# A change to a kernel

A Trainium2 kernel in Tile. Each change is traced through the code before it is run; then its result is given, and at the end why.

## The inputs

From the reference program:

~~~python
D_MODEL = 1024
BATCH = 1
SEQ = 512
DEPTH = 1
ATTN_GROUPS = ((128, 1), (512, 4), (2048, 16))
N_ATTN_GROUPS = len(ATTN_GROUPS)
HEADS_PER_GROUP = 6
ATTN_HEADS = N_ATTN_GROUPS * HEADS_PER_GROUP
HEAD_DIM = 64
ATTN_WIDTH = ATTN_HEADS * HEAD_DIM
ATTN_OUT_WIDTH = HEADS_PER_GROUP * HEAD_DIM
REL_BUCKETS = 32
REL_MAX_DISTANCE = 2048
POOL_WINDOWS = (2, 4, 8, 16)
POOL_WIDTH = D_MODEL
POOL_GROUP = POOL_WIDTH // len(POOL_WINDOWS)
SSD_INNER = D_MODEL
SSD_HEAD_DIM = 64
SSD_HEADS = SSD_INNER // SSD_HEAD_DIM
SSD_GROUPS = 2
SSD_STATE = 128
SSD_CONV = 4
SSD_CHUNK = 128
SSD_XBC = SSD_INNER + 2 * SSD_GROUPS * SSD_STATE
D_FF = 2816
FFN_CONV = 3
N_BRANCH = 3
NORM_EPS = 1e-6
IN_SPLIT_SIZES = (ATTN_WIDTH, ATTN_WIDTH, ATTN_WIDTH, POOL_WIDTH, SSD_INNER, SSD_XBC, SSD_HEADS, N_BRANCH * D_MODEL)
IN_WIDTH = sum(IN_SPLIT_SIZES)
kernel_name = "hybrid_gated_dilattn_pool_ssd_trunk"
~~~

The reference program's inputs, by name, type and shape:

~~~text
x: float32 [1, 512, 1024]
rel_bias: float32 [32, 18]
ln1_g: float32 [1, 1024]
w_in: float32 [1, 1024, 10128]
b_gate: float32 [1, 3072]
w_a: float32 [1, 384, 1024]
pool_w: float32 [1, 4, 256, 256]
pool_scale: float32 [1, 1024]
w_b: float32 [1, 1024, 1024]
ssd_conv_w: float32 [1, 4, 1536]
ssd_conv_b: float32 [1, 1536]
ssd_dt_bias: float32 [1, 16]
ssd_a_log: float32 [1, 16]
ssd_d: float32 [1, 16]
ssd_norm_w: float32 [1, 1024]
w_c: float32 [1, 1024, 1024]
w_o: float32 [1, 1024, 1024]
ln2_g: float32 [1, 1024]
ffn_w_up: float32 [1, 1024, 5632]
ffn_conv_w: float32 [1, 3, 5632]
ffn_conv_b: float32 [1, 5632]
ffn_w_down: float32 [1, 2816, 1024]
final_g: float32 [1024]
~~~

## The kernel

This version passes the check below. Parts that the changes do not touch are left out, as marked.

~~~python
import math
from contextlib import ExitStack
import numpy as np
import concourse.bass as bass
import concourse.tile as tile
from concourse import mybir
from concourse._compat import with_exitstack
F32 = mybir.dt.float32
F32R = mybir.dt.float32r
AF = mybir.ActivationFunctionType
OP = mybir.AluOpType
AX = mybir.AxisListType
P = 128
S = 512
D = 1024
KD = D // P
EPS = 1e-6
HEADS = 6
DH = 64
AW = 1152
GROUPS = ((128, 1), (512, 4), (2048, 16))
BUCKETS = 32
MAXDIST = 2048
NEG = -1e30
SH = 16
DFF = 2816
KF = DFF // P
C_Q, C_K, C_V = 0, AW, 2 * AW
C_POOL = 3 * AW
C_Z = C_POOL + D
C_XBC = C_Z + D
C_DT = C_XBC + 1536
C_GATE = C_DT + SH
R_OFF = (0, 384, 640)
R_LEN = (384, 256, 256)
R_ALL = 896
STEPS = (1, 1, 4)
def _bucket(dist):
    half = BUCKETS // 2
    if dist < half:
        return dist
    large = half + int(math.log(dist / half) / math.log(MAXDIST / half) * (BUCKETS - half))
    return min(large, BUCKETS - 1)
def _constants():
    eye = np.eye(P, dtype=np.float32)
    flip = np.ascontiguousarray(eye[::-1])
    tri = np.triu(np.ones((P, P), np.float32))
    hot = np.zeros((BUCKETS + 1, R_ALL), np.float32)
    for (window, dil), off, n, zero, step in zip(GROUPS, R_OFF, R_LEN, (255, 127, 127), STEPS):
        for j in range(n):
            rel = (zero - j) // step
            if (zero - j) % step == 0 and 0 <= rel <= window // dil:
                hot[_bucket(rel * dil), off + j] = 1.0
            else:
                hot[BUCKETS, off + j] = NEG
    ramp = np.ones((4, 16), np.float32)
    for g in range(4):
        w = 2 << g
        for t in range(w):
            ramp[g, t] = w / (t + 1.0)
    return {"c_eye": eye, "c_flip": flip, "c_tri": tri, "c_hot": hot, "c_ramp": ramp}
class Job:
    def __init__(self, parts, k, c, body):
        self.parts, self.k, self.c, self.body = parts, k, c, body
        self.raw = self.split = None
@with_exitstack
def trunk(ctx: ExitStack, tc, out, x, rel_bias, ln1_g, w_in, b_gate, w_a, pool_w, pool_scale, w_b,
          ssd_conv_w, ssd_conv_b, ssd_dt_bias, ssd_a_log, ssd_d, ssd_norm_w, w_c, w_o, ln2_g,
          ffn_w_up, ffn_conv_w, ffn_conv_b, ffn_w_down, final_g, c_eye, c_flip, c_tri, c_hot, c_ramp):
    nc = tc.nc
    act, dve, pool, pe, sp = nc.scalar, nc.vector, nc.gpsimd, nc.tensor, nc.sync
    x, w_in, w_a, w_b, w_c, w_o = x[0], w_in[0], w_a[0], w_b[0], w_c[0], w_o[0]
    w_up, w_down = ffn_w_up[0], ffn_w_down[0]
    out = out[0]
    cpool = ctx.enter_context(tc.tile_pool(name="const", bufs=1))
    rows = ctx.enter_context(tc.tile_pool(name="rows", bufs=1))
    wraw = ctx.enter_context(tc.tile_pool(name="wraw", bufs=2))
    wspl = ctx.enter_context(tc.tile_pool(name="wspl", bufs=2))
    upool = ctx.enter_context(tc.tile_pool(name="upool", bufs=1))
    big = ctx.enter_context(tc.tile_pool(name="big", bufs=NBIG))
    alp = ctx.enter_context(tc.tile_pool(name="alp", bufs=3))
    tiny = ctx.enter_context(tc.tile_pool(name="tiny", bufs=8))
    psum = ctx.enter_context(tc.tile_pool(name="psum", bufs=4, space=bass.MemoryType.PSUM))
    dram = ctx.enter_context(tc.tile_pool(name="dram", bufs=1, space=bass.MemoryType.DRAM))
    if ORDERED:
        ctx.enter_context(tc.manual_schedule(engines=ORDERED))
    def T(name, dt=F32, shape=(P, S)):
        return big.tile(list(shape), dt, name=name, tag="t")
    def A(name):
        return alp.tile([P, S], F32, name=name, tag="al")
    def MM(name):
        return psum.tile([P, S], F32, name=name, tag="mm")
    def SM(name):
        return psum.tile([P, S], F32, name=name, tag="sm")
    def small(name, shape, dt=F32):
        return tiny.tile(list(shape), dt, name=name, tag="tiny")
    eye = cpool.tile([P, P], F32, name="eye")
    tri = cpool.tile([P, P], F32, name="tri")
    ones = cpool.tile([P, P], F32, name="ones")
    waiting, running = [], []
    def step():
        for it in list(running):
            try:
                next(it)
            except StopIteration:
                running.remove(it)
        if waiting:
            it = waiting.pop(0)
            running.append(it)
            try:
                next(it)
            except StopIteration:
                running.remove(it)
    def finish():
        while waiting or running:
            step()
    def fetch(job):
        raw = job.raw = wraw.tile([P, job.k, job.c], F32, name="raw", tag="raw")
        at = 0
        for src in job.parts:
            n = src.shape[-1]
            sp.dma_start(raw[:, :, at:at + n], src)
            at += n
    def split(job, cuts=1):
        k, c = job.k, job.c
        h = wspl.tile([P, k, c], F32R, name="wh", tag="wh")
        l = wspl.tile([P, k, c], F32R, name="wl", tag="wl")
        w = c // cuts
        for i in range(cuts):
            o = slice(i * w, (i + 1) * w)
            act.copy(h[:, :, o], job.raw[:, :, o])
            dve.tensor_sub(l[:, :, o], job.raw[:, :, o], h[:, :, o].bitcast(F32))
        job.split = h, l
    def wsrc(w, k0, k1, c0, c1):
        return w[k0 * P:k1 * P, c0:c1].rearrange("(k p) c -> p k c", p=P)
    def mm3(ps, wh, wl, xh, xl, ks, first=True, last=True, flip=False):
        n, total = 0, 3 * len(ks)
        for a, b in ((wh, xh), (wh, xl), (wl, xh)):
            for k in ks:
                l, r = (b(k), a(k)) if flip else (a(k), b(k))
                pe.matmul(ps, l, r, start=first and n == 0, stop=last and n == total - 1)
                n += 1
    def chunk_a(ps, ws, j, xh, xl, ks, lo=0, hi=S, k0=0):
        wh, wl = ws
        mm3(ps[:, lo:hi], lambda k: wh[:, k0 + k, j * P:(j + 1) * P],
            lambda k: wl[:, k0 + k, j * P:(j + 1) * P],
            lambda k: xh(k)[:, lo:hi], lambda k: xl(k)[:, lo:hi], ks)
    def jobs_a(w, c0, count, xh, xl, nk, evac, width=256):
        per = width // P
        for i in range(0, count, per):
            def body(ws, i=i):
                for j in range(per):
                    ps = MM("pa")
                    chunk_a(ps, ws, j, xh, xl, range(nk))
                    evac(i + j, ps)
                    step()
            yield Job([wsrc(w, 0, nk, c0 + i * P, c0 + i * P + width)], nk, width, body)
    def jobs_b(parts_of, c, xh, xl, nk, evac, kstep=4, mk=None, blocks=range(4), tail=0):
        acc = {}
        starts = list(range(0, nk, kstep))
        held = []
        def use(k0, k1, ws, tb):
            wh, wl = ws
            mm3(acc[tb][:, :c], lambda k: wh[:, k - k0, :], lambda k: wl[:, k - k0, :],
                lambda k: xh(k, tb), lambda k: xl(k, tb), range(k0, k1),
                k0 == 0, k1 == nk, flip=True)
        for n, k0 in enumerate(starts):
            k1 = min(nk, k0 + kstep)
            def body(ws, n=n, k0=k0, k1=k1):
                if n == 0:
                    for tb in blocks:
                        acc[tb] = (mk or MM)("pb")
                late = n >= len(starts) - tail
                if late:
                    held.append((k0, k1, ws))
                if late and n < len(starts) - 1:
                    return
                for tb in blocks:
                    for a in (held if late else [(k0, k1, ws)]):
                        use(*a, tb)
                    if k1 == nk:
                        evac(tb, acc[tb])
                    step()
            yield Job(parts_of(k0, k1), k1 - k0, c, body)
    def rstd_of(ss, cols, n):
        sq, v, r, t, r2 = (small(nme, [P, cols]) for nme in ("sq", "v", "r", "rt", "r2"))
        dve.tensor_scalar(v, ss, 1.0 / n, EPS, OP.mult, OP.add)
        act.activation(sq, v, AF.Sqrt)
        dve.reciprocal(r, sq)
        if cols == 1:
            dve.scalar_tensor_tensor(t, r, v, r, OP.mult, OP.mult)
        else:
            dve.tensor_mul(t, r, r)
            dve.tensor_mul(t, t, v)
        dve.tensor_scalar(t, t, -0.5, 1.5, OP.mult, OP.add)
        dve.tensor_mul(r2, t, r)
        return r2
    def squares(eng, src, ss):
        junk = T("junk")
        if eng is act:
            act.activation(junk, src, AF.Square, accum_out=ss)
        else:
            dve.scalar_tensor_tensor(junk, src, 1.0, src, OP.mult, OP.mult, accum_out=ss)
    def grow(src):
        g = rows.tile([P, D], F32, name="grow", tag="grow")
        sp.dma_start(g, src.partition_broadcast(P))
        return g
    def norm_to_T(halves, g, uh, ul, tb):
        ss = small("ss", [P, 2])
        squares(act, halves[0], ss[:, 0:1])
        squares(dve, halves[1], ss[:, 1:2])
        xg = T("xg")
        pool.tensor_tensor(xg, halves[1], g[:, S:], OP.mult)
        s1 = small("s1", [P, 1])
        dve.tensor_tensor(s1, ss[:, 0:1], ss[:, 1:2], OP.add)
        r = rstd_of(s1, 1, D)
        us = [T("u0"), T("u1")]
        dve.scalar_tensor_tensor(us[0], halves[0], r, g[:, :S], OP.mult, OP.mult)
        act.mul(us[1], xg, r)
        yield
        for h in range(2):
            ps = SM("uT")
            for j in range(4):
                pe.transpose(ps[:, j * P:(j + 1) * P], us[h][:, j * P:(j + 1) * P], eye)
            pv = ps.rearrange("p (j t) -> p j t", j=4)
            hh = uh[:, 4 * h:4 * h + 4, tb * P:(tb + 1) * P]
            act.copy(hh, pv)
            dve.tensor_sub(ul[:, 4 * h:4 * h + 4, tb * P:(tb + 1) * P], pv, hh.bitcast(F32))
    uh = upool.tile([P, KD, S], F32R, name="uh", tag="uh")
    ul = upool.tile([P, KD, S], F32R, name="ul", tag="ul")
    def uhk(k):
        return uh[:, k, :]
    def ulk(k):
        return ul[:, k, :]
    def columns(specs, name):
        total = sum(n for _, n in specs)
        r = T(name + "r")
        c = cpool.tile([P, total], F32, name=name)
        at, offs = 0, []
        for src, n in specs:
            sp.dma_start(r[at:at + n, :P], src)
            offs.append(at)
            at += n
        def turn():
            ps = SM(name + "p")
            pe.transpose(ps[:, :total], r[:total, :P], eye[:total, :total])
            dve.tensor_copy(c, ps[:, :total])
        return c, offs, turn
    bias = []
    def bias_rows():
# ... lines 251 to 254 left out
        rd = dram.tile([HEADS, R_ALL], F32, name="rdram")
        dve.memset(relb[:, :18], 1.0)
        sp.dma_start(relb[:BUCKETS, :18], rel_bias)
        sp.dma_start(hot[0][:BUCKETS + 1, :S], c_hot[:, :S])
        sp.dma_start(hot[1][:BUCKETS + 1, :R_ALL - S], c_hot[:, S:])
        sp.dma_start(fl[:, :P], c_flip)
        yield
        def part(tiles, lo, n):
            i = lo // S
            return tiles[i][:, lo - i * S:lo - i * S + n]
        ps_r = [SM("psr0"), SM("psr1")]
        for g, (off, n) in enumerate(zip(R_OFF, R_LEN)):
            lo = off
            while lo < off + n:
                m = min(off + n, (lo // S + 1) * S) - lo
                pe.matmul(part(ps_r, lo, m)[:HEADS], relb[:BUCKETS + 1, 6 * g:6 * g + 6],
                          part(hot, lo, m)[:BUCKETS + 1], start=True, stop=True)
                lo += m
        for i in range(2):
            m = (S, R_ALL - S)[i]
            dve.tensor_copy(rv[i][:HEADS, :m], ps_r[i][:HEADS, :m])
            sp.dma_start(rd[:, i * S:i * S + m], rv[i][:HEADS, :m])
        for i in range(6):
            b = T(f"b{i}")
            spans = ((0, 256, 0),) if i < 3 else ((1, P, 0), (2, P, 256))
            for g, width, at in spans:
                src = bass.AP(tensor=rd.tensor, offset=rd.offset + R_OFF[g] + 2 * (i % 3) * R_ALL,
                              ap=[[1, P], [R_ALL, 2], [1, width]])
# ... lines 283 to 291 left out
    def bias_of(g, h):
        if g == 0:
            return bias[h // 2][:, (h % 2) * 256:(h % 2) * 256 + 256]
        o = 256 * (g - 1) + (h % 2) * P
        return bias[3 + h // 2][:, o:o + P]
    def perm(ap, g):
        return ap if g == 0 else ap.rearrange("p (j r) -> p r j", r=4)
    def grouped(ap, g):
        return ap if g == 0 else ap.rearrange("p (r j) -> p r j", r=4)
    def vstat(u, k, g, b):
        return u[:, k, b * P:(b + 1) * P] if g == 0 else u[:, k, b:S:4]
    dtr = cpool.tile([P, 4, SH], F32, name="dtr")
    V, QK, OT, NM, LS = {}, {}, {}, {}, {}
    def v_jobs(g):
        extra = SH if g == 0 else 0
        def parts(k0, k1):
            c = C_V + 384 * g
            r = [wsrc(w_in, k0, k1, c, c + 384)]
            if extra:
                r.append(wsrc(w_in, k0, k1, C_DT, C_DT + SH))
            return r
        def evac(tb, ps):
            t = T(f"v{g}")
            (act.copy if tb % 2 else dve.tensor_copy)(t[:, :384], ps[:, :384])
            if extra:
                dve.tensor_copy(dtr[:, tb, :], ps[:, 384:400])
            V[g, tb] = t
        return jobs_b(parts, 384 + extra, lambda k, tb: vstat(uh, k, g, tb),
                      lambda k, tb: vstat(ul, k, g, tb), KD, evac)
    def qk_jobs(g):
        for i in range(3):
            def body(ws, i=i):
                for j, which in enumerate("qk"):
                    ps = MM("pqk")
                    chunk_a(ps, ws, j, uhk, ulk, range(KD))
                    t = T(f"{which}{g}")
                    if which == "q":
                        act.mul(grouped(t, g), perm(ps, g), 0.125)
                    else:
                        dve.tensor_copy(grouped(t, g), perm(ps, g))
                    QK[which, g, i] = t
                    step()
            cq, ck = C_Q + 384 * g + i * P, C_K + 384 * g + i * P
            yield Job([wsrc(w_in, 0, KD, cq, cq + P), wsrc(w_in, 0, KD, ck, ck + P)], KD, 256, body)
    def attend(g):
        nm = cpool.tile([P, 4, HEADS], F32, name=f"nm{g}")
        ls = cpool.tile([P, 4, HEADS], F32, name=f"ls{g}")
        if g == 0:
            banks = [[(1, 0, 2), (2, 1, 2)], [(3, 2, 2), (0, 0, 1)]]
        else:
            banks = [[(n, n, 1) for n in range(4)]]
        outs = {}
        def item(h, nb, bank):
            c, pb = h // 2, DH * (h % 2)
            q, k = QK["q", g, c], QK["k", g, c]
            b = bias_of(g, h)
            ps = SM("ps")
            off, spans = 0, []
            for n, kb, w in bank:
                pe.matmul(ps[:, off:off + w * P], q[pb:pb + DH, n * P:(n + 1) * P],
                          k[pb:pb + DH, kb * P:(kb + w) * P], start=True, stop=True)
                spans.append((n, kb, w, off))
                off += w * P
            total = off
            sb, pr = T("sb"), T("pr")
            if g == 0 and total == 384:
                dve.tensor_tensor(sb[:, :256], ps[:, :256], b, OP.add)
                dve.tensor_tensor(sb[:, 256:384], ps[:, 256:384], b[:, P:], OP.add)
                for n, kb, w, off in spans:
                    dve.tensor_reduce(nm[:, n, h:h + 1], sb[:, off:off + w * P],
                                      AX.X, OP.max, negate=True)
            else:
                n = len(bank)
                dve.tensor_tensor(sb.rearrange("p (n c) -> p n c", n=n),
                                  ps.rearrange("p (n c) -> p n c", n=n),
                                  b.unsqueeze(1).to_broadcast([P, n, S // n]), OP.add)
                n0 = bank[0][0]
                dve.tensor_reduce(nm[:, n0:n0 + n, h], sb.rearrange("p (n c) -> p n c", n=n),
                                  AX.X, OP.max, negate=True)
            for n, kb, w, off in spans:
                act.activation(pr[:, off:off + w * P], sb[:, off:off + w * P], AF.Exp,
                               bias=nm[:, n, h:h + 1], accum_out=ls[:, n, h:h + 1])
            yield
            yield
            pt = SM("pt")
            for o in range(0, total, P):
                pe.transpose(pt[:, o:o + P], pr[:, o:o + P], eye)
            prt = T("prt")
            (act.copy if h % 2 else dve.tensor_copy)(prt[:, :total], pt[:, :total])
            yield
            if c not in outs:
                outs[c] = SM("po")
            po = outs[c]
            for n, kb, w, off in spans:
                for i in range(w):
                    pe.matmul(po[pb:pb + DH, n * P:(n + 1) * P],
                              V[g, kb + i][:, h * DH:(h + 1) * DH],
                              prt[:, off + i * P:off + (i + 1) * P], start=i == 0, stop=i == w - 1)
            if h % 2 and nb == len(banks) - 1:
                o = T(f"o{g}")
                (act.copy if c % 2 else dve.tensor_copy)(perm(o, g), grouped(po, g))
                OT[g, c] = o
        def stats():
            for src, store, nme in ((nm, NM, "nmT"), (ls, LS, "lsT")):
                ps = SM("pst")
                for n in range(4):
                    pe.transpose(ps[:HEADS, n * P:(n + 1) * P], src[:, n, :], eye)
                t = T(nme)
                dve.tensor_copy(perm(t[:HEADS], g), grouped(ps[:HEADS], g))
                store[g] = t
            return
            yield
        for h in range(HEADS):
            for nb, bank in enumerate(banks):
                waiting.append(item(h, nb, bank))
        waiting.append(stats())
    AO = []
    def combine():
# ... lines 410 to 426 left out
        wd = dram.tile([3, HEADS, S], F32, name="wd")
# ... lines 428 to 446 left out
    def split_o(c):
        ah, al = T("ah", F32R), T("al", F32R)
        act.copy(ah, OT[0, c])
        dve.tensor_sub(al, OT[0, c], ah.bitcast(F32))
        AO.append((ah, al))
    ramp = cpool.tile([P, 4, 16], F32, name="ramp")
    DP, YB = {}, {}
    def pool_evac(m, ps):
        g = m // 2
        w = 2 << g
        u = T("pu")
        act.copy(u, ps)
        cur, sh = u, 1
        while sh < w:
            nxt = T("psw")
            pool.tensor_tensor(nxt[:, sh:], cur[:, sh:], cur[:, :S - sh], OP.add)
            pool.tensor_copy(nxt[:, :sh], cur[:, :sh])
            cur, sh = nxt, sh * 2
        pool.tensor_tensor(cur[:, :w], cur[:, :w], ramp[:, g, :w], OP.mult)
        def later():
            yield
            d = T("pd")
            dve.scalar_tensor_tensor(d, cur, 1.0 / w, u, OP.mult, OP.subtract)
            dh, dl = T("pdh", F32R), T("pdl", F32R)
            act.copy(dh, d)
            dve.tensor_sub(dl, d, dh.bitcast(F32))
            DP[m] = (dh, dl)
        running.append(later())
    def pool_out_job():
        def body(ws):
            for m in range(8):
                g, j = m // 2, m % 2
                ps = MM("ppw")
                chunk_a(ps, ws, j, lambda k: DP[2 * g + k][0], lambda k: DP[2 * g + k][1], range(2),
                        k0=2 * g)
                yh, yl = T("ybh", F32R), T("ybl", F32R)
                sc = col[:, o_ps + m:o_ps + m + 1]
                act.mul(yh, ps, sc)
                dve.scalar_tensor_tensor(yl, ps, sc, yh.bitcast(F32), OP.mult, OP.subtract)
                YB[m] = (yh, yl)
                if m % 4 == 3:
                    step()
        yield Job([pool_w[0].rearrange("g (k p) d -> p (g k) d", p=P)], 8, 256, body)
    XS, YT, Y = {}, {}, {}
    def xbc_evac(m, ps):
        t = T("xcv")
        act.activation(t, ps, AF.Identity, bias=col[:, o_cb + m:o_cb + m + 1],
                       scale=col[:, o_cw + 36 + m:o_cw + 36 + m + 1])
        for k in range(3):
            sh = 3 - k
            dve.scalar_tensor_tensor(t[:, sh:], ps[:, :S - sh],
                                     col[:, o_cw + 12 * k + m:o_cw + 12 * k + m + 1],
                                     t[:, sh:], OP.mult, OP.add)
        XS[m] = t
    n16 = 4 * SH
    cst = {}
    def ssd_prep():
        f = lambda nme: cst.setdefault(nme, cpool.tile([P, n16], F32, name=nme))
        b16 = cst["b16"] = cpool.tile([P, 3, SH], F32, name="b16")
        for i, src in enumerate((ssd_dt_bias, ssd_a_log, ssd_d)):
            sp.dma_start(b16[:, i, :], src[0].partition_broadcast(P))
        yield
        v4 = lambda t: t.rearrange("p (a b) -> p a b", a=4)
        bc = lambda i: b16[:, i, :].unsqueeze(1).to_broadcast([P, 4, SH])
        xx, t, u, s, zz, dtv, a = (f(nme) for nme in ("dtx", "dtt", "dtu", "dts", "dtz", "dtv", "dta"))
        dve.tensor_tensor(v4(xx), dtr, bc(0), OP.add)
        dve.scalar_tensor_tensor(t, xx, -1.0, xx, OP.mult, OP.max)
        act.activation(t, t, AF.Exp, scale=-1.0)
        act.activation(b16[:, 1, :], b16[:, 1, :], AF.Exp)
        yield
        dve.tensor_scalar(u, t, 2.0, None, OP.add)
        dve.reciprocal(u, u)
        dve.tensor_mul(s, t, u)
        dve.tensor_mul(zz, s, s)
        dve.tensor_scalar(u, zz, 2.0 / 17, 2.0 / 15, OP.mult, OP.add)
        for d in (13, 11, 9, 7, 5, 3, 1):
            dve.tensor_mul(u, u, zz)
            dve.tensor_scalar(u, u, 2.0 / d, None, OP.add)
        dve.tensor_mul(u, u, s)
        dve.scalar_tensor_tensor(dtv, xx, 0.0, u, OP.max, OP.add)
        dve.scalar_tensor_tensor(v4(a), v4(dtv), -1.0, bc(1), OP.mult, OP.mult)
        yield
        ps = SM("pcs")
        pe.matmul(ps[:, :n16], tri, a, start=True, stop=True)
        pe.matmul(ps[:, n16:2 * n16], ones, a, start=True, stop=True)
        acs, tot, dec, ea = (f(nme) for nme in ("acs", "tot", "dec", "ea"))
        dve.tensor_copy(acs, ps[:, :n16])
        dve.tensor_copy(tot, ps[:, n16:2 * n16])
        dve.tensor_tensor(dec, tot, acs, OP.subtract)
        act.activation(dec, dec, AF.Exp)
        act.activation(tot, tot, AF.Exp)
        act.activation(ea, acs, AF.Exp)
        yield
        pt = SM("pact")
        for c in range(4):
            pe.transpose(pt[:SH, c * P:(c + 1) * P], acs[:, c * SH:(c + 1) * SH], eye)
        at = T("acst")
        dve.tensor_copy(at[:SH], pt[:SH])
        ad = cst["ad"] = dram.tile([SH, S], F32, name="ad")
        sp.dma_start(ad, at[:SH])
    def hb(t, c, h0, n=8):
        return t[:, c * SH + h0:c * SH + h0 + n].unsqueeze(2).to_broadcast([P, n, DH])
    def h3(t):
        return t.rearrange("p (h d) -> p h d", h=8)
    btok, prev = {}, {}
    def btok_item(gi):
        ps = SM("pbt")
        for c in range(4):
            pe.transpose(ps[:, c * P:(c + 1) * P], XS[8 + gi][:, c * P:(c + 1) * P], eye)
        t = btok[gi] = T("btok")
        act.copy(t, ps)
        return
        yield
    def ssd_item(c, gi):
# ... lines 561 to 568 left out
        ps = SM("pxs")
        for j in range(4):
            pe.transpose(ps[:, j * P:(j + 1) * P], XS[4 * gi + j][:, cs], eye)
        xc, y = T("xc"), T("y")
        dve.tensor_tensor(h3(xc), h3(ps), hb(dtv, c, 8 * gi), OP.mult)
        dve.tensor_tensor(h3(y), h3(ps), b16[:, 2, 8 * gi:8 * gi + 8].unsqueeze(2)
                          .to_broadcast([P, 8, DH]), OP.mult)
        Y[c, gi] = y
        pcb = SM("pcb")
        pe.matmul(pcb[:, :P], XS[8 + gi][:, cs], XS[10 + gi][:, cs], start=True, stop=True)
        cbt = T("cbt", F32, (P, P))
        dve.tensor_tensor(cbt, pcb[:, :P], tri, OP.mult)
        if c < 3:
            xd = T("xd")
            pool.tensor_tensor(h3(xd), h3(xc), hb(dec, c, 8 * gi), OP.mult)
        yield
        for q in range(2):
            a3 = als[q].rearrange("p (h l) -> p h l", h=4)
            for j in range(4):
                i = c * SH + 8 * gi + 4 * q + j
                dve.tensor_scalar(a3[:, j, :], a3[:, j, :], acs[:, i:i + 1], 0.0, OP.subtract, OP.min)
            act.activation(als[q], als[q], AF.Exp)
            eng = pool if q else dve
            eng.tensor_tensor(a3, a3, cbt.unsqueeze(1).to_broadcast([P, 4, P]), OP.mult)
        if c and c < 3:
            nw = T("st")
            pool.tensor_tensor(h3(nw), h3(prev[gi]), hb(tot, c, 8 * gi), OP.mult)
        yield
        yield
        py = SM("py")
        for q in range(2):
            for j in range(4):
                o = (4 * q + j) * DH
                pe.matmul(py[:, o:o + DH], als[q][:, j * P:(j + 1) * P], xc[:, o:o + DH],
                          start=True, stop=True)
        if c:
            po = SM("pyo")
            pe.matmul(po, XS[10 + gi][:, cs], prev[gi], start=True, stop=True)
            t = T("yo")
            dve.tensor_tensor(h3(t), h3(po), hb(ea, c, 8 * gi), OP.mult)
        dve.tensor_tensor(y, y, py, OP.add)
        if c:
            pool.tensor_tensor(y, y, t, OP.add)
# ... lines 612 to 620 left out
    def ssd_start():
        for m in range(12):
            act.activation(XS[m], XS[m], AF.Silu)
        for gi in range(2):
            waiting.append(btok_item(gi))
        for c in range(4):
            for gi in range(2):
                waiting.append(ssd_item(c, gi))
                waiting.append(iter(()))
    ssg = cpool.tile([P, 8], F32, name="ssg")
    def z_jobs(gi):
        def evac(tb, ps):
            t = T("zs")
            act.activation(t, ps, AF.Silu)
            y = Y[tb, gi]
            dve.tensor_tensor(y, y, t, OP.mult)
            squares(act, y, ssg[:, 4 * gi + tb:4 * gi + tb + 1])
        return jobs_b(lambda k0, k1: [wsrc(w_in, k0, k1, C_Z + S * gi, C_Z + S * gi + S)], S,
                      lambda k, tb: uh[:, k, tb * P:(tb + 1) * P],
                      lambda k, tb: ul[:, k, tb * P:(tb + 1) * P], KD, evac)
# ... lines 641 to 643 left out
        for tb in range(4):
# ... lines 645 to 658 left out
    MG, MH, SG = {}, {}, {}
    def gate_jobs(b, lo=0, hi=8):
        def evac(m, ps):
            s = SG[b, lo + m] = T("sg")
            o = o_bg + 8 * b + lo + m
            act.activation(s, ps, AF.Sigmoid, bias=col[:, o:o + 1])
        return jobs_a(w_in, C_GATE + b * D + lo * P, hi - lo, uhk, ulk, KD, evac)
    def branch_jobs(b, w, parts, nk, last=False):
        def evac(m, ps):
            s = SG[b, m]
            dve.tensor_tensor(s, s, ps, OP.mult)
            if m not in MG:
                MG[m] = s
                return
            (dve if last else pool).tensor_tensor(MG[m], MG[m], s, OP.add)
            if last:
                h, l = T("mgh", F32R), T("mgl", F32R)
                act.copy(h, MG[m])
                dve.tensor_sub(l, MG[m], h.bitcast(F32))
                MH[m] = (h, l)
        return jobs_a(w, 0, 8, lambda k: parts[k][0], lambda k: parts[k][1], nk, evac,
                      width=256 if nk > 4 else 512)
    X1 = {}
    nxt = {}
    def load_x1():
        nxt["g2"] = grow(ln2_g[0])
        for tb in range(4):
            for h in range(2):
                t = X1[tb, h] = T("x1")
                sp.dma_start(t, x[tb * P:(tb + 1) * P, h * S:(h + 1) * S])
    def wo_jobs(pair, h):
        def evac(tb, ps):
            t = X1[tb, h]
            dve.tensor_tensor(t, t, ps, OP.add)
            if h:
                if "uh" not in nxt:
                    nxt["uh"] = upool.tile([P, KD, S], F32R, name="uh2", tag="uh")
                    nxt["ul"] = upool.tile([P, KD, S], F32R, name="ul2", tag="ul")
                running.append(norm_to_T([X1[tb, 0], X1[tb, 1]], nxt["g2"], nxt["uh"], nxt["ul"], tb))
        return jobs_b(lambda k0, k1: [wsrc(w_o, k0, k1, h * S, h * S + S)], S,
                      lambda k, tb: MH[k][0][:, tb * P:(tb + 1) * P],
                      lambda k, tb: MH[k][1][:, tb * P:(tb + 1) * P], KD, evac,
                      blocks=(2 * pair, 2 * pair + 1))
    ACTS = {}
    ff = {}
    def ff_cols():
        ff["c0"], (ff["w0"],), t0 = columns([
            (ffn_conv_w[0].rearrange("k (c p) -> (k c) p", p=P)[0:128], 128)], "fcol0")
        ff["c1"], (ff["w1"], ff["b"]), t1 = columns([
            (ffn_conv_w[0].rearrange("k (c p) -> (k c) p", p=P)[128:132], 4),
            (ffn_conv_b[0].rearrange("(c p) -> c p", p=P), 44)], "fcol1")
        def turn():
            yield
            yield
            t0()
            t1()
        running.append(turn())
    def fw(k, m):
        i = 44 * k + m
        return ff["c0"][:, i:i + 1] if i < 128 else ff["c1"][:, i - 128:i - 127]
    HC = {}
    def up_evac(m, ps):
        t = HC[m] = T("hc")
        act.activation(t, ps, AF.Identity, bias=ff["c1"][:, ff["b"] + m:ff["b"] + m + 1], scale=fw(2, m))
        for k in range(2):
            sh = 2 - k
            dve.scalar_tensor_tensor(t[:, sh:], ps[:, :S - sh], fw(k, m), t[:, sh:], OP.mult, OP.add)
        if m < KF:
            act.activation(t, t, AF.Silu)
            return
        a = HC[m - KF]
        pool.tensor_tensor(a, a, t, OP.mult)
        def later():
            yield
            h, l = T("fh", F32R), T("fl", F32R)
            act.copy(h, a)
            dve.tensor_sub(l, a, h.bitcast(F32))
            ACTS[m - KF] = (h, l)
        running.append(later())
    def up_jobs():
        held = []
        for p in range(KF // 2):
            for half in range(2):
                def body(ws, p=p, half=half):
                    uh2, ul2 = nxt["uh"], nxt["ul"]
                    xh, xl = (lambda k: uh2[:, k, :]), (lambda k: ul2[:, k, :])
                    if p == 0:
                        for j in range(2):
                            ps = MM("pu")
                            chunk_a(ps, ws, j, xh, xl, range(KD), 0, 256)
                            held.append((ws, j, ps, KF * half + j))
                            step()
                        if half == 0:
                            return
                        for ws_, j, ps, m in held:
                            chunk_a(ps, ws_, j, xh, xl, range(KD), 256, S)
                            up_evac(m, ps)
                            step()
                        return
                    for j in range(2):
                        ps = MM("pu")
                        chunk_a(ps, ws, j, xh, xl, range(KD))
                        up_evac(KF * half + 2 * p + j, ps)
                        step()
                c = half * DFF + p * 256
                yield Job([wsrc(w_up, 0, KD, c, c + 256)], KD, 256, body)
    fin = {}
    def down_jobs(h):
        def evac(tb, ps):
            gf = fin["g"]
            t = X1[tb, h]
            dve.tensor_tensor(t, t, ps, OP.add)
            if h == 0:
                ss = fin[tb] = cpool.tile([P, 2], F32, name=f"fss{tb}")
                squares(act, t, ss[:, 0:1])
                pool.tensor_tensor(t, t, gf[:, :S], OP.mult)
                return
            ss = fin[tb]
            squares(act, t, ss[:, 1:2])
            s1 = small("s1", [P, 1])
            dve.tensor_tensor(s1, ss[:, 0:1], ss[:, 1:2], OP.add)
            r = rstd_of(s1, 1, D)
            dve.scalar_tensor_tensor(t, t, r, gf[:, S:], OP.mult, OP.mult)
            act.mul(X1[tb, 0], X1[tb, 0], r)
            for i in (1, 0):
                sp.dma_start(out[tb * P:(tb + 1) * P, i * S:(i + 1) * S], X1[tb, i])
        return jobs_b(lambda k0, k1: [wsrc(w_down, k0, k1, h * S, h * S + S)], S,
                      lambda k, tb: ACTS[k][0][:, tb * P:(tb + 1) * P],
                      lambda k, tb: ACTS[k][1][:, tb * P:(tb + 1) * P], KF, evac,
                      mk=(MM, SM)[h], tail=2 if h else 0)
    class Call:
        def __init__(self, fn):
            self.fn = fn
    def program():
        yield from jobs_a(w_in, C_POOL, 8, uhk, ulk, KD, pool_evac)
        yield Call(lambda: waiting.append(bias_rows()))
        yield from gate_jobs(1)
        yield from pool_out_job()
        yield from branch_jobs(1, w_b, YB, 8)
        for g in range(3):
            yield from v_jobs(g)
            yield from qk_jobs(g)
            yield Call(lambda g=g: attend(g))
            if g == 0:
                yield Call(lambda: waiting.insert(0, ssd_prep()))
        yield Call(lambda: waiting.append(combine()))
        yield from jobs_a(w_in, C_XBC, 12, uhk, ulk, KD, xbc_evac)
        yield Call(ssd_start)
        yield from gate_jobs(0)
        yield from branch_jobs(0, w_a, AO, 3)
        yield Call(lambda: cst.setdefault("norm_w", grow(ssd_norm_w[0])))
        yield from gate_jobs(2, 0, 4)
        yield from z_jobs(0)
        yield from z_jobs(1)
        yield Call(lambda: waiting.extend([y_norm(0), y_norm(1)]))
        yield from gate_jobs(2, 4, 8)
        yield Call(finish)
        yield from branch_jobs(2, w_c, YT, 8, last=True)
        yield Call(load_x1)
        for pair in range(2):
            for h in range(2):
                yield from wo_jobs(pair, h)
            if pair == 0:
                yield Call(ff_cols)
        yield from up_jobs()
        yield Call(lambda: fin.setdefault("g", grow(final_g)))
        yield Call(finish)
        yield from down_jobs(0)
        yield from down_jobs(1)
    jobs = list(program())
    weights = [j for j in jobs if isinstance(j, Job)]
    xin, warm = {}, small("warm", [P, 1])
    dve.memset(warm, 1.0)
    act.activation(warm, warm, AF.Sqrt)
    for tb in range(4):
        for h in range(2):
            t = xin[tb, h] = T("xin")
            sp.dma_start(t, x[tb * P:(tb + 1) * P, h * S:(h + 1) * S])
        if tb == 0:
            g1 = grow(ln1_g[0])
            sp.dma_start(eye, c_eye)
        if tb in (1, 3):
            fetch(weights[tb // 2])
    sp.dma_start(tri, c_tri)
    sp.dma_start(ramp, c_ramp.partition_broadcast(P))
    col, (o_cw, o_cb, o_bg, o_ps), turn = columns([
        (ssd_conv_w[0].rearrange("k (c p) -> (k c) p", p=P), 48),
        (ssd_conv_b[0].rearrange("(c p) -> c p", p=P), 12),
        (b_gate[0].rearrange("(c p) -> c p", p=P), 24),
        (pool_scale[0].rearrange("(c p) -> c p", p=P), 8)], "col")
    dve.memset(ones, 1.0)
    blocks = [norm_to_T([xin[tb, 0], xin[tb, 1]], g1, uh, ul, tb) for tb in range(4)]
    def go(tb):
        next(blocks[tb], None)
    first = []
    def begin(n, lo, hi):
        for j in range(2):
            if lo == 0:
                first.append(MM("pa"))
            chunk_a(first[2 * n + j], weights[n].split, j, uhk, ulk, range(KD), lo, hi)
            if hi == S:
                pool_evac(2 * n + j, first[2 * n + j])
                step()
    go(0), go(0), go(1)
    split(weights[0], 2)
    go(1)
    go(2)
    begin(0, 0, 256)
    go(2), go(3)
    split(weights[1])
    go(3)
    begin(1, 0, 256)
    turn()
    fetch(weights[2])
    fetch(weights[3])
    begin(0, 256, S)
    split(weights[2])
    begin(1, 256, S)
    n = 0
    for job in jobs:
        if not isinstance(job, Job):
            job.fn()
            continue
        if n >= 2:
            if n + 1 < len(weights) and weights[n + 1].split is None:
                split(weights[n + 1])
            if n + 2 < len(weights) and weights[n + 2].raw is None:
                fetch(weights[n + 2])
            if n + 3 < len(weights) and weights[n + 3].raw is None:
                fetch(weights[n + 3])
            job.body(job.split)
        n += 1
    finish()
from concourse.engine_type import EngineType
ORDERED = {EngineType.PE, EngineType.Activation, EngineType.DVE, EngineType.Pool}
NBIG = 55
_INS = ['x', 'rel_bias', 'ln1_g', 'w_in', 'b_gate', 'w_a', 'pool_w', 'pool_scale', 'w_b',
        'ssd_conv_w', 'ssd_conv_b', 'ssd_dt_bias', 'ssd_a_log', 'ssd_d', 'ssd_norm_w', 'w_c',
        'w_o', 'ln2_g', 'ffn_w_up', 'ffn_conv_w', 'ffn_conv_b', 'ffn_w_down', 'final_g']
def kernel(**inputs):
    import concourse.bacc as _bacc
    from concourse.bass_utils import run_bass_kernel_spmd as _run
    nc = _bacc.Bacc("TRN2", target_bir_lowering=False, num_devices=1, dynamic_dma_scratch_size=1024)
    arrays, args = {}, {}
    def put(name, a):
        a = np.ascontiguousarray(a)
        arrays[f"in_{name}_dram"] = a
        args[name] = nc.dram_tensor(f"in_{name}_dram", a.shape, mybir.dt.from_np(a.dtype),
                                    kind="ExternalInput").ap()
# ... lines 908 to 911 left out
    o = nc.dram_tensor("out_0_dram", (1, S, D), F32, kind="ExternalOutput").ap()
# ... lines 913 to 917 left out
~~~

## The check

Each version is built for the chip and then run in the instruction-level simulator with its race detector on. The run must end, and the outputs must be finite and agree with the reference within bounds. A version can fail by a data race, a semaphore race, a deadlock, NaN or inf, wrong values, a read of memory that it has not written, or a refusal by the build. The simulator fills memory that was never written with NaN and refuses most reads of bytes that still belong to an earlier tile. Tile gives a tile its slot at its first write; tiles of one tag take their slots in the order in which the code first writes them, while other ready work may be reordered; a deadlock over slots is found when the kernel is built.

## Change 1, to the kernel above

~~~diff
--- before.py
+++ after.py
@@ -114,13 +114,14 @@
     def finish():
         while waiting or running:
             step()
-    def fetch(job):
+    def fetch(job, cuts=1):
         raw = job.raw = wraw.tile([P, job.k, job.c], F32, name="raw", tag="raw")
         at = 0
         for src in job.parts:
-            n = src.shape[-1]
-            sp.dma_start(raw[:, :, at:at + n], src)
-            at += n
+            n = src.shape[-1] // cuts
+            for i in range(cuts):
+                sp.dma_start(raw[:, :, at:at + n], src[:, :, i * n:(i + 1) * n])
+                at += n
     def split(job, cuts=1):
         k, c = job.k, job.c
         h = wspl.tile([P, k, c], F32R, name="wh", tag="wh")
@@ -180,7 +181,8 @@
                         use(*a, tb)
                     if k1 == nk:
                         evac(tb, acc[tb])
-                    step()
+                    if tb % 2:
+                        step()
             yield Job(parts_of(k0, k1), k1 - k0, c, body)
     def rstd_of(ss, cols, n):
         sq, v, r, t, r2 = (small(nme, [P, cols]) for nme in ("sq", "v", "r", "rt", "r2"))
@@ -205,19 +207,18 @@
         g = rows.tile([P, D], F32, name="grow", tag="grow")
         sp.dma_start(g, src.partition_broadcast(P))
         return g
-    def norm_to_T(halves, g, uh, ul, tb):
-        ss = small("ss", [P, 2])
+    def norm_squares(halves, g):
+        ss, xg = small("ss", [P, 2]), T("xg")
         squares(act, halves[0], ss[:, 0:1])
         squares(dve, halves[1], ss[:, 1:2])
-        xg = T("xg")
         pool.tensor_tensor(xg, halves[1], g[:, S:], OP.mult)
-        s1 = small("s1", [P, 1])
-        dve.tensor_tensor(s1, ss[:, 0:1], ss[:, 1:2], OP.add)
-        r = rstd_of(s1, 1, D)
+        return ss, xg
+    def norm_apply(halves, g, xg, r):
         us = [T("u0"), T("u1")]
         dve.scalar_tensor_tensor(us[0], halves[0], r, g[:, :S], OP.mult, OP.mult)
         act.mul(us[1], xg, r)
-        yield
+        return us
+    def norm_turn(us, uh, ul, tb):
         for h in range(2):
             ps = SM("uT")
             for j in range(4):
@@ -226,6 +227,13 @@
             hh = uh[:, 4 * h:4 * h + 4, tb * P:(tb + 1) * P]
             act.copy(hh, pv)
             dve.tensor_sub(ul[:, 4 * h:4 * h + 4, tb * P:(tb + 1) * P], pv, hh.bitcast(F32))
+    def norm_item(halves, g, uh, ul, tb):
+        ss, xg = norm_squares(halves, g)
+        s1 = small("s1", [P, 1])
+        dve.tensor_tensor(s1, ss[:, 0:1], ss[:, 1:2], OP.add)
+        us = norm_apply(halves, g, xg, rstd_of(s1, 1, D))
+        yield
+        norm_turn(us, uh, ul, tb)
     uh = upool.tile([P, KD, S], F32R, name="uh", tag="uh")
     ul = upool.tile([P, KD, S], F32R, name="ul", tag="ul")
     def uhk(k):
@@ -258,6 +266,7 @@
         sp.dma_start(hot[0][:BUCKETS + 1, :S], c_hot[:, :S])
         sp.dma_start(hot[1][:BUCKETS + 1, :R_ALL - S], c_hot[:, S:])
         sp.dma_start(fl[:, :P], c_flip)
+        yield
         yield
         def part(tiles, lo, n):
             i = lo // S
@@ -353,7 +362,7 @@
                 spans.append((n, kb, w, off))
                 off += w * P
             total = off
-            sb, pr = T("sb"), T("pr")
+            sb = T("sb")
             if g == 0 and total == 384:
                 dve.tensor_tensor(sb[:, :256], ps[:, :256], b, OP.add)
                 dve.tensor_tensor(sb[:, 256:384], ps[:, 256:384], b[:, P:], OP.add)
@@ -369,15 +378,14 @@
                 dve.tensor_reduce(nm[:, n0:n0 + n, h], sb.rearrange("p (n c) -> p n c", n=n),
                                   AX.X, OP.max, negate=True)
             for n, kb, w, off in spans:
-                act.activation(pr[:, off:off + w * P], sb[:, off:off + w * P], AF.Exp,
+                act.activation(sb[:, off:off + w * P], sb[:, off:off + w * P], AF.Exp,
                                bias=nm[:, n, h:h + 1], accum_out=ls[:, n, h:h + 1])
             yield
             yield
             pt = SM("pt")
             for o in range(0, total, P):
-                pe.transpose(pt[:, o:o + P], pr[:, o:o + P], eye)
-            prt = T("prt")
-            (act.copy if h % 2 else dve.tensor_copy)(prt[:, :total], pt[:, :total])
+                pe.transpose(pt[:, o:o + P], sb[:, o:o + P], eye)
+            (act.copy if h % 2 else dve.tensor_copy)(sb[:, :total], pt[:, :total])
             yield
             if c not in outs:
                 outs[c] = SM("po")
@@ -386,7 +394,7 @@
                 for i in range(w):
                     pe.matmul(po[pb:pb + DH, n * P:(n + 1) * P],
                               V[g, kb + i][:, h * DH:(h + 1) * DH],
-                              prt[:, off + i * P:off + (i + 1) * P], start=i == 0, stop=i == w - 1)
+                              sb[:, off + i * P:off + (i + 1) * P], start=i == 0, stop=i == w - 1)
             if h % 2 and nb == len(banks) - 1:
                 o = T(f"o{g}")
                 (act.copy if c % 2 else dve.tensor_copy)(perm(o, g), grouped(po, g))
@@ -526,6 +534,7 @@
         dve.scalar_tensor_tensor(dtv, xx, 0.0, u, OP.max, OP.add)
         dve.scalar_tensor_tensor(v4(a), v4(dtv), -1.0, bc(1), OP.mult, OP.mult)
         yield
+        yield
         ps = SM("pcs")
         pe.matmul(ps[:, :n16], tri, a, start=True, stop=True)
         pe.matmul(ps[:, n16:2 * n16], ones, a, start=True, stop=True)
@@ -588,8 +597,7 @@
                 i = c * SH + 8 * gi + 4 * q + j
                 dve.tensor_scalar(a3[:, j, :], a3[:, j, :], acs[:, i:i + 1], 0.0, OP.subtract, OP.min)
             act.activation(als[q], als[q], AF.Exp)
-            eng = pool if q else dve
-            eng.tensor_tensor(a3, a3, cbt.unsqueeze(1).to_broadcast([P, 4, P]), OP.mult)
+            dve.tensor_tensor(a3, a3, cbt.unsqueeze(1).to_broadcast([P, 4, P]), OP.mult)
         if c and c < 3:
             nw = T("st")
             pool.tensor_tensor(h3(nw), h3(prev[gi]), hb(tot, c, 8 * gi), OP.mult)
@@ -680,6 +688,7 @@
                       width=256 if nk > 4 else 512)
     X1 = {}
     nxt = {}
+    late = []
     def load_x1():
         nxt["g2"] = grow(ln2_g[0])
         for tb in range(4):
@@ -694,7 +703,9 @@
                 if "uh" not in nxt:
                     nxt["uh"] = upool.tile([P, KD, S], F32R, name="uh2", tag="uh")
                     nxt["ul"] = upool.tile([P, KD, S], F32R, name="ul2", tag="ul")
-                running.append(norm_to_T([X1[tb, 0], X1[tb, 1]], nxt["g2"], nxt["uh"], nxt["ul"], tb))
+                it = norm_item([X1[tb, 0], X1[tb, 1]], nxt["g2"], nxt["uh"], nxt["ul"], tb)
+                next(it)
+                (late if pair else running).append(it)
         return jobs_b(lambda k0, k1: [wsrc(w_o, k0, k1, h * S, h * S + S)], S,
                       lambda k, tb: MH[k][0][:, tb * P:(tb + 1) * P],
                       lambda k, tb: MH[k][1][:, tb * P:(tb + 1) * P], KD, evac,
@@ -747,7 +758,8 @@
                             ps = MM("pu")
                             chunk_a(ps, ws, j, xh, xl, range(KD), 0, 256)
                             held.append((ws, j, ps, KF * half + j))
-                            step()
+                            if len(held) in (2, 3):
+                                next(late.pop(0), None)
                         if half == 0:
                             return
                         for ws_, j, ps, m in held:
@@ -828,46 +840,59 @@
     jobs = list(program())
     weights = [j for j in jobs if isinstance(j, Job)]
     xin, warm = {}, small("warm", [P, 1])
+    dve.memset(ones, 1.0)
     dve.memset(warm, 1.0)
     act.activation(warm, warm, AF.Sqrt)
-    for tb in range(4):
+    wm = SM("wm")
+    for i in range(WARM):
+        pe.matmul(wm[:, :P], ones, ones, start=True, stop=True)
+    def load_x(tb):
         for h in range(2):
             t = xin[tb, h] = T("xin")
             sp.dma_start(t, x[tb * P:(tb + 1) * P, h * S:(h + 1) * S])
-        if tb == 0:
-            g1 = grow(ln1_g[0])
-            sp.dma_start(eye, c_eye)
-        if tb in (1, 3):
-            fetch(weights[tb // 2])
-    sp.dma_start(tri, c_tri)
+    load_x(0)
+    load_x(1)
+    g1 = grow(ln1_g[0])
+    sp.dma_start(eye, c_eye)
+    fetch(weights[0], 2)
+    fetch(weights[1])
+    load_x(2)
+    load_x(3)
     sp.dma_start(ramp, c_ramp.partition_broadcast(P))
     col, (o_cw, o_cb, o_bg, o_ps), turn = columns([
         (ssd_conv_w[0].rearrange("k (c p) -> (k c) p", p=P), 48),
         (ssd_conv_b[0].rearrange("(c p) -> c p", p=P), 12),
         (b_gate[0].rearrange("(c p) -> c p", p=P), 24),
         (pool_scale[0].rearrange("(c p) -> c p", p=P), 8)], "col")
-    dve.memset(ones, 1.0)
-    blocks = [norm_to_T([xin[tb, 0], xin[tb, 1]], g1, uh, ul, tb) for tb in range(4)]
-    def go(tb):
-        next(blocks[tb], None)
-    first = []
+    sp.dma_start(tri, c_tri)
+    def norm_pair(tb):
+        pairs = [[xin[t, 0], xin[t, 1]] for t in (tb, tb + 1)]
+        sq = [norm_squares(p, g1) for p in pairs]
+        s2 = small("s2", [P, 2])
+        for i in range(2):
+            dve.tensor_tensor(s2[:, i:i + 1], sq[i][0][:, 0:1], sq[i][0][:, 1:2], OP.add)
+        r = rstd_of(s2, 2, D)
+        us = [norm_apply(pairs[i], g1, sq[i][1], r[:, i:i + 1]) for i in range(2)]
+        return lambda: [norm_turn(us[i], uh, ul, tb + i) for i in range(2)]
+    first = [MM("pa") for _ in range(4)]
     def begin(n, lo, hi):
-        for j in range(2):
-            if lo == 0:
-                first.append(MM("pa"))
-            chunk_a(first[2 * n + j], weights[n].split, j, uhk, ulk, range(KD), lo, hi)
-            if hi == S:
+        wh, wl = weights[n].split
+        for a, b, i in ((wh, uh, 0), (wh, ul, 1), (wl, uh, 2)):
+            for j in range(2):
+                for k in range(KD):
+                    pe.matmul(first[2 * n + j][:, lo:hi], a[:, k, j * P:(j + 1) * P], b[:, k, lo:hi],
+                              start=i + k == 0, stop=i == 2 and k == KD - 1)
+        if hi == S:
+            for j in range(2):
                 pool_evac(2 * n + j, first[2 * n + j])
                 step()
-    go(0), go(0), go(1)
+    norm_pair(0)()
     split(weights[0], 2)
-    go(1)
-    go(2)
     begin(0, 0, 256)
-    go(2), go(3)
-    split(weights[1])
-    go(3)
+    split(weights[1], 2)
+    go = norm_pair(2)
     begin(1, 0, 256)
+    go()
     turn()
     fetch(weights[2])
     fetch(weights[3])
@@ -892,6 +917,7 @@
 from concourse.engine_type import EngineType
 ORDERED = {EngineType.PE, EngineType.Activation, EngineType.DVE, EngineType.Pool}
 NBIG = 55
+WARM = 24
 _INS = ['x', 'rel_bias', 'ln1_g', 'w_in', 'b_gate', 'w_a', 'pool_w', 'pool_scale', 'w_b',
         'ssd_conv_w', 'ssd_conv_b', 'ssd_dt_bias', 'ssd_a_log', 'ssd_d', 'ssd_norm_w', 'w_c',
         'w_o', 'ln2_g', 'ffn_w_up', 'ffn_conv_w', 'ffn_conv_b', 'ffn_w_down', 'final_g']
~~~

### Trace

**Step 1. Hunks.**
- `fetch`: a part may be cut into `cuts` DMAs into `raw` (tag "raw").
- `jobs_b`: `step()` only after odd `tb`.
- `norm_to_T` becomes `norm_squares`, `norm_apply`, `norm_turn`, `norm_item` (tags "tiny", "t", "sm"; uh/ul).
- `bias_rows` and `ssd_prep`: one more `yield` each.
- `attend`: `pr` and `prt` give way to `sb` in place.
- `ssd_item`: the product with `cbt` moves from Pool to DVE for q=1.
- `wo_jobs`: the first half of the norm runs inside `evac`; pair 1's items go to `late`.
- `up_jobs`: the p == 0 `step()` becomes `next(late.pop(0), None)` when `len(held) in (2, 3)`.
- Prologue: warm matmuls into `wm`, new load order, `norm_pair`, new `begin`.

**Step 2. `fetch(weights[0], 2)`.** The one part has 256 columns, so n = 128: `raw[:, :, 0:128]` takes `src[:, :, 0:128]` and `raw[:, :, 128:256]` takes `src[:, :, 128:256]`. With cuts=1 the slice is the whole part, and `at` advances by 384 then 16 for v_jobs(0). All 256 columns are written.

**Step 3. Prologue operands.** `dve.memset(ones, 1.0)` now precedes the warm matmuls, so `ones` is written before PE reads it. `wm` takes one "sm" bank and nobody reads it; its release follows the 24th matmul. `eye` is loaded before the first transposes. `ramp` and `col` are loaded before `pool_evac` and `turn`.

**Step 4. "tiny", 8 slots.** First writes run warm, ss0, ss1, s2, v, sq, r, rt, r2. Does the ninth block? `warm` ends at its Sqrt, before any of these need its slot. For the second pair, ss0 needs a slot, and the first pair's ss0 ends at the s2 adds. With cols=2 `rstd_of` takes the `tensor_mul` pair, all operands [P, 2]; `r[:, i:i+1]` is a legal [P, 1] scalar. No cycle here.

**Step 5. `begin`.** `first` holds four "mm" tiles, one bank each. For each j, `start=i + k == 0` is true once per half and `stop` is at i=2, k=7. The j groups are in different banks, so interleaving them does not clear bits of one another. The second half's start clears the bank's bits, but the Trainium skill's PSUM page says that only bits go, not data, and columns 0–255 are complete by then. `begin(0, 0, 256)` reads uh columns 0–255, written by `norm_pair(0)()`. Columns 256–511 come from `go()`, before `begin(0, 256, S)`. The terms are hh, hl, lh as in `mm3`.

**Step 6. `attend` in place.** Exp writes the span it reads, element for element. The transposes read `sb`, then the copy of `pt` overwrites `sb`; `pt` depends on the transposes, so the overwrite follows them. The final matmuls read `sb[:, off + i*P:...]`, all within `total`. Values match the former `prt`.

**Step 7. Fewer steps.** After `attend(0)` waiting holds 12 items, stats and ssd_prep: 14. v_jobs(1) and qk_jobs(1) give 4 + 6 = 10 steps, likewise group 2, so 20. With 7 + 7 + 1 more, 29 entries; xbc's 12 steps bring 32, so `combine` starts at step 29. Eleven steps remain before `branch_jobs(0)`; combine's body is partly left out, so its exact need is not settled here. The SSD queue has 18 entries; the last `ssd_item` is 17th, and 20 steps precede `z_jobs(0)`. Its part up to `y += py` is reached on its fourth `next`, step 20. Z evacuation comes later still.

**Step 8. wo_jobs and ff_cols.** Pair 0: tb 0 and tb 1 run the first half in `evac`, then the step at tb=1 runs both `norm_turn`s. uh2 columns 0–255 are traced. `turn` in ff_cols meets two steps in wo_jobs(1, 0) and two in wo_jobs(1, 1); it finishes on the third, before any `up_evac`. `late` then holds tb 2 and tb 3.

**Step 9. up_jobs, p == 0, by hand.** Name the jobs a (half 0), b (half 1), c (p=1, half 0). `held` is shared.
- Main loop at a: `split(b)`, then body a. j=0: held 1, no pop. j=1: held 2, pops tb 2 and traces its `norm_turn`.
- Main loop at b: `split(weights[n + 1])` is `split(c)`, then body b. j=0: held 3, pops tb 3, whose `norm_turn` is traced only now. j=1: held 4. Then the held loop runs columns 256–511 for all four, two of them with a's weights.

**Step 10. Does `split(c)` have slots?** `wspl` has `bufs=2`, tags "wh" and "wl". At `split(c)` the slots hold a and b. The tile of a is still to be read by `chunk_a(ps, ws_, j, xh, xl, range(KD), 256, S)` in body b. So `act.copy(h[:, :, o], ...)` of c must wait until PE finishes those matmuls. That alone is harmless if PE can reach them without later ACT work.

**Step 11. Can PE reach them?** They read `uh2[:, k, 256:512]`, which includes tb 3's columns 384–511. Those are written by `act.copy(hh, pv)` and `dve.tensor_sub(ul...)` in tb 3's `norm_turn`, traced after `split(c)`. `ORDERED` contains Activation, DVE and PE under `tc.manual_schedule`, so ACT takes its instructions in code order. The cycle is: ACT copy of c waits for a's slot; a's slot waits for PE's held matmuls; those wait for tb 3's ACT copy; that copy stands behind the ACT copy of c. DVE adds the same cycle through "wl".

**Step 12. Did the earlier version have it?** There tb 2's turn ran in the step after tb 3's evacuation, and tb 3's ran in the first `step()` of body a, ahead of `split(c)`. Its held matmuls needed no ACT work behind `split(c)`; the four accumulators fit the four "mm" banks. So the change creates the cycle by delaying tb 3 to `len(held) == 3`.

**Step 13. Remaining place.** The DVE product with `cbt` is SBUF to SBUF, same shapes and legal.

**Step 14. Weighing.** The cycle of step 11 depends on no timing: two slots, fixed order on ACT, and a held reader. The combine count of step 7 is only unsettled. The forecast is a slot deadlock found when the kernel is built.

Verdict before the run: it deadlocks (chance of passing: 5 in 100).

### Result

The version deadlocked.

~~~text
DeadlockException: Deadlock detected!
Tile wh_5495 (needed by I-5497, InstTensorCopy from kernel.py::132) is waiting for a slot of tag 'wh' (without tag= or offset=, a tile's tag is its name) of pool 'wspl' (bufs=2); all of that tag's slots are held by wh_5345, wh_5425.
Tile raw_5499 (needed by I-5500, InstDMACopy from kernel.py::123) is waiting for a slot of tag 'raw' (without tag= or offset=, a tile's tag is its name) of pool 'wraw' (bufs=2); all of that tag's slots are held by raw_5349, raw_5429.
If the tiles on a line above must be live at the same time, raise bufs= for their tag or give some of them another tag.
  line 939, in kernel: with tile.TileContext(nc) as tc:
~~~

## Trying a fix

Step 11 found this fault: `wh_5495` is job c's split, and `wh_5345` and `wh_5425` are a's and b's. `raw_5499` waits behind the same blocked split. The repair must trace tb 3's turn before `split(c)`, hence inside body a.

~~~diff
--- before.py
+++ after.py
@@ -759,5 +759,5 @@
                             chunk_a(ps, ws, j, xh, xl, range(KD), 0, 256)
                             held.append((ws, j, ps, KF * half + j))
-                            if len(held) in (2, 3):
+                            if len(held) in (1, 2):
                                 next(late.pop(0), None)
                         if half == 0:
~~~

Body a now pops tb 2 after its first chunk and tb 3 after its second, so every copy that fills `uh2` columns 256 to 511 precedes `split(c)` on ACT and DVE. Both late items are consumed, and the held matmuls can release a's slot. The four accumulators still fit the "mm" banks, and "sm" tiles are used in turn. The remaining risk is a later fault that the deadlock hid; nothing printed points to one. Chance of passing: 90 in 100.

The patched version passed the check.

The pass confirms that tracing both turns inside body a clears the deadlock, and the check met no later fault; the patched version was not run on a chip. The patch cures the fault and keeps the rest of the change; each of the two late turns is traced one chunk earlier than the change had it, tb 2's before a's second chunk and tb 3's before b's first. "The repair must trace tb 3's turn before `split(c)`" is too strong: `split(c)` could instead be traced later. No printed place needs the same mending.

## Why change 1 failed

A split copy into a reused `wspl` slot must not stand, on an engine in code order, ahead of a copy that the slot's last readers need. The rule follows from `bufs=2` and `ORDERED`; the message shows the wait and the holders of the slots, and the patch, which moves only the two turns, bears out the order. Before the change, the first `step()` of body a traced tb 3's turn, so the held matmuls needed nothing behind c's split.

On a chip. The build stops while the instructions are being ordered, so no program exists and nothing reaches a chip.

The trace in hindsight. The forecast of a slot deadlock was right. Steps 9 to 11 decided it, and they hold; step 12 names what protected the passing kernel. The trace did not foresee the wait on tag `raw`, which follows from the blocked split. Step 7's doubt over `combine`, and the parts of `ssd_item`, rest on left-out lines; the patched version's pass, with those hunks unchanged, settles them for the check.

To carry over. When a change delays a producer traced by hand under a fixed engine order, check whether a write that takes a slot on the same engine now stands before it while the slot's holder is still to be read by an instruction that needs that producer.
